# A change to a kernel

A Trainium2 kernel in Tile. Each change is traced through the code before it is run; then its result is given, and at the end why.

## The inputs

From the reference program:

~~~python
D_MODEL = 1024
BATCH = 1
SEQ = 1024
DEPTH = 1
CTX_LEN = 256
GRID_W = 64
RET_HEADS = 4
RET_DK = 128
RET_DV = 128
RET_QK = RET_HEADS * RET_DK
RET_V = RET_HEADS * RET_DV
DIFF_HEADS = 4
DIFF_HD = 64
DIFF_DV = 2 * DIFF_HD
DIFF_QK = DIFF_HEADS * 2 * DIFF_HD
DIFF_V = DIFF_HEADS * DIFF_DV
MIX_WIDTH = RET_V + DIFF_V
IN_COLS = 2 * RET_QK + 2 * RET_V + 2 * DIFF_QK + DIFF_V
D_FF = 2816
CONV_WIDTH = 3
CHUNK = 128
Q_BLOCK = 128
ROPE_BASE = 10000.0
EPS = 1e-6
GN_EPS = 1e-5
N_MOD = 6
kernel_name = "hybrid_retention_diffattn_dit_layer"
_drawn_inputs = setup_inputs
def setup_inputs(seed: int = 0) -> dict:
    key = jax.random.key(seed)
    ks = jax.random.split(key, 20)
    f32 = jnp.float32
    D = D_MODEL
    a = 5.0 + jnp.arange(RET_HEADS, dtype=f32)
    base_logit = jnp.log(2.0 ** a - 1.0)
    return {
        "x": jax.random.normal(ks[0], (BATCH, SEQ, D), f32),
        "c": jax.random.normal(ks[1], (BATCH, D), f32),
        "ctx": jax.random.normal(ks[2], (BATCH, CTX_LEN, D), f32),
        "c_ctx": jax.random.normal(ks[3], (D,), f32),
        "w_mod": jax.random.normal(ks[4], (DEPTH, D, N_MOD * D), f32) * (0.5 * D ** -0.5),
        "b_mod": jax.random.normal(ks[5], (DEPTH, N_MOD * D), f32) * 0.02,
        "norm1_g": 1.0 + 0.02 * jax.random.normal(ks[6], (DEPTH, D), f32),
        "w_in": jax.random.normal(ks[7], (DEPTH, D, IN_COLS), f32) * D ** -0.5,
        "ret_decay_logit": base_logit[None, None, :] + 0.1 * jax.random.normal(ks[8], (DEPTH, 2, RET_HEADS), f32),
        "ret_gn_g": 1.0 + 0.02 * jax.random.normal(ks[9], (DEPTH, 2, RET_V), f32),
        "diff_lambda": 0.1 * jax.random.normal(ks[10], (DEPTH, 4, DIFF_HD), f32),
        "diff_subln_g": 1.0 + 0.02 * jax.random.normal(ks[11], (DEPTH, DIFF_V), f32),
        "w_out": jax.random.normal(ks[12], (DEPTH, MIX_WIDTH, D), f32) * MIX_WIDTH ** -0.5,
        "norm2_g": 1.0 + 0.02 * jax.random.normal(ks[13], (DEPTH, D), f32),
        "w_up": jax.random.normal(ks[14], (DEPTH, D, 2 * D_FF), f32) * D ** -0.5,
        "conv_w": jax.random.normal(ks[15], (DEPTH, CONV_WIDTH, 2 * D_FF), f32) * CONV_WIDTH ** -0.5,
        "conv_b": 0.02 * jax.random.normal(ks[16], (DEPTH, 2 * D_FF), f32),
        "w_down": jax.random.normal(ks[17], (DEPTH, D_FF, D), f32) * D_FF ** -0.5,
        "final_g": 1.0 + 0.02 * jax.random.normal(ks[18], (D,), f32),
    }
def setup_inputs(seed=0):
    import zlib
    import numpy as np
    out = dict(_drawn_inputs(seed))
    spreads = {}
    factors = {'norm1_g': 6.214,
     'ret_gn_g': 8.0,
     'diff_lambda': 5.072,
     'diff_subln_g': 8.0,
     'norm2_g': 8.0,
     'conv_b': 8.0,
     'final_g': 2.903}
    for name, (base, spread) in spreads.items():
        noise = np.random.default_rng([zlib.crc32(name.encode()), seed]).standard_normal(out[name].shape)
        drawn = base * np.exp(spread * noise) if base else spread * noise
        out[name] = __import__('jax').numpy.asarray(drawn.astype(out[name].dtype))
    for name, factor in factors.items():
        out[name] = (out[name] * factor).astype(out[name].dtype)
    return out
~~~

## The kernel

This version passes the check below. Parts that the changes do not touch are left out, as marked.

~~~python
import itertools
from contextlib import ExitStack, nullcontext
import concourse.bass as bass
import concourse.tile as tile
from concourse import mybir
from concourse._compat import with_exitstack
F32 = mybir.dt.float32
F32R = mybir.dt.float32r
BF16 = mybir.dt.bfloat16
AF = mybir.ActivationFunctionType
ALU = mybir.AluOpType
AX = mybir.AxisListType
PSUM = bass.MemoryType.PSUM
DRAM = bass.MemoryType.DRAM
P = 128
D = 1024
KD = D // P
L = 1024
NT = L // P
# ... lines 20 to 23 left out
H = 4
# ... lines 25 to 42 left out
K_Q = K_REL + 2 * H * P
K_M = K_Q + 2 * H * P
K_K = K_M + 2 * P
NCONST = K_K + 2 * H
# ... lines 47 to 54 left out
OPS = dict(S="scores", M="least", E="exp", R="ratio", C="combine", T="turn", K="turned", V="values", O="out", Q="square", f="rstd", n="norm", Y="final", h="high", l="low")
# ... lines 56 to 58 left out
def r32(ap):
    return ap.bitcast(F32)
# ... lines 61 to 77 left out
):
    nc = tc.nc
    mm = nc.tensor.matmul
    kp = ctx.enter_context(tc.tile_pool(name="kp", bufs=1))
    edge = ctx.enter_context(tc.tile_pool(name="edge", bufs=1, side="right"))
    dr = ctx.enter_context(tc.tile_pool(name="dr", bufs=1, space=DRAM))
# ... lines 84 to 90 left out
    mhalf = kp.tile([P, 32], F32, name="mhalf")
    nc.vector.memset(mhalf, -0.5)
    ones = kp.tile([P, P], F32, name="ones")
    nc.vector.memset(ones, 1.0)
    def rsqrt(out_ap, in_ap, mul, eps, n):
        nc.vector.tensor_scalar(out=out_ap, in0=in_ap, scalar1=mul, scalar2=eps, op0=ALU.mult, op1=ALU.add)
        nc.gpsimd.tensor_tensor(out=out_ap, in0=out_ap, in1=mhalf[:, :n], op=ALU.pow)
    def order_only(ins, before):
        tc.add_manual_dep(ins, before.name, mybir.DependencyInfo(mybir.DependencyClass.NoSync, mybir.DependencyReason.DATA), reason="order")
    def in_order(start, engines=FORCE):
        last = {}
        for ins in nc.cur_bb.bb.instructions[start:]:
            if ins.engine not in engines:
                continue
            if ins.engine in last:
                order_only(ins, last[ins.engine])
            last[ins.engine] = ins
    def passes(ps, lt, rt, first, last, more=False):
        lh, ll = lt
        rh, rl = rt
# ... lines 111 to 113 left out
    rk_d = [dr.tile([P, L], F32, name=f"rk{h}") for h in range(H)]
    kvg_d = [dr.tile([P, H, 3, 2, P], F32, name=f"kvg{g}") for g in range(NKT // 2)]
    mod_d = [dr.tile([8, P, P], F32, name=f"mod{i}") for i in range(4)]
    part_d = [dr.tile([16, 32, 32], F32, name=f"part{i}") for i in range(4)]
    row_d = [dr.tile([32, 32], F32, name=f"row{i}") for i in range(4)]
    dq_d = [dr.tile([64, 2, 2, L], F32, name=f"dq{h}") for h in range(H)]
    dk_d = [dr.tile([64, 2, 2, LK], F32, name=f"dk{h}") for h in range(H)]
    dv_d = dr.tile([LK, 512], F32, name="dvd")
    x1_d = [dr.tile([P, D], F32, name=f"x1d{t}") for t in range(NT)]
# ... lines 123 to 131 stand in the diff
    nlam = kp.tile([P, 1], F32, name="nlam")
    subg = kp.tile([P, 2, H], F32, name="subg")
    aload = ctx.enter_context(ExitStack())
    with ExitStack() as p1:
        pctx = p1.enter_context(ExitStack())
        first = ExitStack()
        xr = first.enter_context(tc.tile_pool(name="xr", bufs=1, side="right"))
        hp = p1.enter_context(tc.tile_pool(name="hp", bufs=1))
        psx = p1.enter_context(ExitStack())
        pst = psx.enter_context(tc.tile_pool(name="pst1", bufs=3, space=PSUM, side="right"))
# ... lines 142 to 145 left out
        banks = dict(mm=itertools.cycle([ps_b] * 3 + [ps_a] * 2))
# ... lines 147 to 150 left out
        ev = p1.enter_context(tc.tile_pool(name="ev", bufs=2))
        wp = p1.enter_context(tc.tile_pool(name="wp", bufs=5))
        hT = [[hp.tile([P, KD, 512], F32R, name=f"hT{a}{i}") for i in range(2)] for a in range(2)]
        xs0 = [xr.tile([P, D], F32, name=f"xs{t}") for t in range(4)]
# ... lines 155 to 159 left out
        def split_slice(src, pool, spare=False):
            raw = ev.tile([P, 2, 512], F32, name="raw", tag="xhl") if spare else wr.tile([P, 2, 512], F32, name="raw")
            newest_raw[:] = newest_raw[-1:] + [nc.sync.dma_start(out=raw, in_=src)]
            if spare:
                order_only(newest_raw[1].ins, newest_raw[0].ins)
            whi = pool.tile([P, 2, 512], F32R, name="whi")
            wlo = pool.tile([P, 2, 512], F32R, name="wlo")
            high_parts.append(nc.scalar.copy(whi, raw))
            low_parts.append(nc.vector.tensor_tensor(out=wlo, in0=raw, in1=r32(whi), op=ALU.subtract))
            return whi, wlo
        last_low = []
        def stream_parts(b):
            sl = []
            def more():
                kk = len(sl)
                sl.append(split_slice(w_in[b][:, 2 * kk : 2 * kk + 2, :], m2p if (b, kk) in ((5, 1), (2, 3)) else wp, (b, kk) == (4, 3)))
                if (b, kk) == (1, 3):
                    last_low.append(low_parts[-1])
            def get(k, c0, c1):
                return tuple(t[:, k % 2, c0:c1] for t in sl[k // 2])
            return get, more
        def stream_block(b):
            get, more = stream_parts(b)
            for _ in range(KD // 2):
                more()
            return get
        rp = p1.enter_context(tc.tile_pool(name="rp", bufs=1))
        late = p1.enter_context(ExitStack())
        wr = late.enter_context(tc.tile_pool(name="wr", bufs=2))
# ... lines 189 to 197 left out
        def load_kv(h, g, nm, s0):
            kv = rt.tile([P, 2, 2, P], F32, name=nm, bufs=4)
# ... lines 200 to 203 left out
        def dv_row(c):
            return dv_d[c * P : (c + 1) * P, :].rearrange("p (h e) -> p h e", h=H)
        class Pair:
            def __init__(self, n):
                self.h, self.g = divmod(n, NT // 2)
                self.k = rt.tile([P, 2, P], F32, name="rk")
# ... lines 210 to 212 left out
            def score(self):
# ... lines 214 to 216 left out
                self.qq = rt.tile(over, F32, name="qq")
                nc.gpsimd.tensor_tensor(out=self.qq, in0=q.unsqueeze(2).to_broadcast(over), in1=qd[:, self.h].unsqueeze(1).to_broadcast(over), op=ALU.mult)
# ... lines 219 to 221 left out
                self.sc = rt.tile(over, F32, name="sc")
                nc.vector.tensor_tensor(out=self.sc, in0=pc.unsqueeze(2).to_broadcast(over), in1=dec[:, self.h].unsqueeze(1).to_broadcast(over), op=ALU.mult)
            def output(self, s):
                if s == 0:
                    self.po = tr_tile([P, 2, 2, P], "po")
                for d in range(2):
                    mm(self.po[:, s, d, :], self.sc[:, s, d, :], self.v[:, s, :], start=True, stop=False)
                    mm(self.po[:, s, d, :], self.qq[:, s, d, :], states_at[self.h][d][:, 2 * self.g + s, :], start=False, stop=True)
            def squares(self):
                self.o = rt.tile([P, 2, 2, P], F32, name="o")
                nc.scalar.copy(self.o, self.po)
                jk = rt.tile([P, P], BF16, name="jk")
                self.ss = rt.tile([P, 4], F32, name="ss")
# ... lines 235 to 241 stand in the diff
                    nc.vector.scalar_tensor_tensor(out=o, in0=o, scalar=self.ss[:, i : i + 1], in1=gn[:, i % 2, self.h * P : (self.h + 1) * P], op0=ALU.mult, op1=ALU.mult)
                self.y = rt.tile([P, 2, P], F32, name="y")
                nc.gpsimd.tensor_tensor(out=self.y, in0=self.o[:, :, 0, :], in1=self.o[:, :, 1, :], op=ALU.add)
                last_y[:] = [nc.gpsimd.tensor_tensor(out=self.y, in0=self.y, in1=self.sg, op=ALU.mult)]
            def turn(self, behind=None):
                pt = tr_tile([P, 2, P], "pyt")
                for s in range(2):
                    ins = nc.tensor.transpose(pt[:, s, :], self.y[:, s, :], ident)
# ... lines 250 to 264 stand in the diff
            one = [(0, 0, (0, 1)), (1, 0, (1, 0))]
            for g in range(1, 5):
                one += [(0, g, (0, 1) if g < 4 else (0,)), (1, 5 - g, (1, 0) if g < 4 else (1,))]
            seq = [(h, *step) for h in heads for step in one]
            kvs = []
            def load_until(n):
                for i in range(len(kvs), min(n, len(seq))):
                    h, d, g, _ = seq[i]
                    kvs.append(kvs[-1] if g == 0 and d == 1 else load_kv(h, g, "kvs", 0))
            def scaled_keys(i):
                h, d = seq[i][:2]
                ks = rt.tile([P, 2, P], F32, name="ks")
                keyed.append(nc.scalar.activation(ks, kvs[i][:, 0], AF.Copy, scale=kd[:, h, d : d + 1]))
                return ks
            load_until(4)
            yield
            ahead = scaled_keys(0)
            for i, (h, d, g, cs) in enumerate(seq):
                if i % len(one) == 0:
                    states_at[h] = [rt.tile([P, NT, P], F32, name=f"S{e}") for e in range(2)]
# ... lines 285 to 289 left out
                pu = tr_tile([P, 2, P], "pu")
                for c in cs:
                    mm(pu[:, c, :], ks[:, c, :], kv[:, 1, c, :], start=True, stop=True)
                for c in cs:
                    made[d] += 1
                    k = made[d] if made[d] >= 0 else NT - 1
                    dst = states_at[h][d][:, NT - 1 - k if d else k, :]
                    if last[d] is None:
                        nc.vector.tensor_copy(dst, pu[:, c, :])
                    else:
# ... lines 300 to 310 stand in the diff
            pairs, more = {}, states((2, 3))
            for n in range(-2, n_pairs + 3):
                if n + 2 < n_pairs:
                    pairs[n + 2] = Pair(n + 2)
                if n == -2:
                    continue
                if n + 1 < n_pairs:
                    pairs[n + 1].score()
                forming = per_head <= n < 3 * per_head
                if n == per_head - 1 or forming and n % 2 == 0:
                    next(more)
                yield
                if 0 <= n < n_pairs:
                    pairs[n].output(0)
                yield
                if forming:
                    next(more)
                yield
                if n == n_pairs + 2:
                    for _ in range(4):
                        yield
                    pairs[n - 3].turn(newest[0])
                elif n >= 3:
                    pairs[n - 3].turn()
# ... lines 335 to 341 stand in the diff
                    weight_sum(last_y[0])
                if forming:
                    next(more)
                yield
                yield
        side = {"g": iter(()), "rate": 0.0, "due": 0.0}
        def tick():
            side["due"] += side["rate"]
            while side["due"] >= 1.0:
                side["due"] -= 1.0
# ... lines 352 to 357 left out
        def natural(wget, lhs, tiles, finish):
            for t in tiles:
                pt = mm_tile("pn")
                for k in range(KD):
                    ins = passes(pt, lhs(t, k), wget(k, 0, 512), k == 0, k == KD - 1)
                    tick()
                stops.append(ins)
                finish(t, pt)
        def store_to(dst, func=AF.Copy, scale=1.0, c0=0, center=False):
            def fin(t, pt):
                st = ev.tile([P, 4, P], F32, name="st")
                nc.scalar.activation(st.rearrange("p h e -> p (h e)"), pt, func, scale=scale)
                if center:
# ... lines 371 to 373 left out
                    nc.vector.tensor_tensor(out=st, in0=st, in1=mu.unsqueeze(2).to_broadcast([P, 4, P]), op=ALU.subtract)
                nc.sync.dma_start(out=dst(c0 + t), in_=st)
            return fin
        def split_store(src, dst, eng=nc.vector):
            n = src.shape[-1]
            hl = ev.tile([P, 2, 512], F32R, name="xhl")
            nc.scalar.copy(hl[:, 0, :n], src)
            eng.tensor_tensor(out=hl[:, 1, :n], in0=src, in1=r32(hl[:, 0, :n]), op=ALU.subtract)
            nc.sync.dma_start(out=dst.rearrange("p m a l -> (p m) a l"), in_=r32(hl[:, :, :n]))
        def rotated(pt, dst, rtab, blk, scale, col0, h, hf, eng=nc.vector):
            if dst is None and hf == 0:
# ... lines 385 to 387 left out
            if dst is None:
                turned_q[h, hf] = xa
            xb = ev.tile([P, 512], F32, name="xb")
            halves = [nc.scalar.activation(xb[q : q + 64, :], pt[64 - q : P - q, :], AF.Copy, scale=scale) for q in (0, 64)]
            cs, sn = rtab[hf][:, 0, :], rtab[hf][:, 1, :]
            newest_read[:] = [nc.vector.scalar_tensor_tensor(out=xa, in0=pt, scalar=scale, in1=cs, op0=ALU.mult, op1=ALU.mult)]
            turned_by = eng.tensor_tensor(out=xb, in0=xb, in1=sn, op=ALU.mult)
            if eng is nc.gpsimd:
                first_turned.append(turned_by)
            both = nc.vector.tensor_tensor(out=xa, in0=xa, in1=xb, op=ALU.add)
            rotations.append((halves, newest_read[0], both))
# ... lines 399 to 401 left out
            elif dst is not None:
                nc.sync.dma_start(out=dst[h][:, c0 : c0 + 512], in_=xa)
            return xa
        def natural_copy(xa, h, hf):
# ... lines 406 to 409 left out
            key_copies.append(nc.scalar.copy(st, pk))
            for i in range(2):
                nc.sync.dma_start(out=kvg_d[1 + 2 * hf + i][:, h, 0], in_=st[:, 2 * i : 2 * i + 2, :])
        def transposed(wget, dst, rtab, blk, scale, col0, order, nat=False, eng=nc.vector):
            todo = None
            for h, hf in order:
                pt = mm_tile("pl")
                for k in range(KD):
                    newest[:] = [passes(pt, wget(k, h * P, (h + 1) * P), tuple(hT[a][hf][:, k, :] for a in range(2)), k == 0, k == KD - 1)]
# ... lines 419 to 421 left out
                xa = rotated(pt, dst, rtab, blk, scale, col0, h, hf, eng)
# ... lines 423 to 425 left out
        def modulations2():
            def load(n):
                wt = m2p.tile([P, D], F32, name="wm2", bufs=4)
# ... lines 429 to 432 left out
            for n in range(4 * KD + 3):
                if n < 4 * KD:
                    wts.append(load(n))
                i, k = divmod(n - 3, KD)
                if k == 0 and n >= 3:
                    done, acc = acc, m2p.tile([P, D], F32, name="macc", bufs=2)
                    nc.gpsimd.memset(acc, 0.0)
                    tc.keep_in_program_order(nc.sync.dma_start(out=acc[0:1, :], in_=rows[:, R_BMOD + (2 + i) * D : R_BMOD + (3 + i) * D]))
                if n >= 3:
                    added = nc.vector.scalar_tensor_tensor(out=acc, in0=wts.pop(0), scalar=csil[:, k, 0:1], in1=acc, op0=ALU.mult, op1=ALU.add)
                    if i == 3 and k > 3:
                        late_adds.append(added)
                if k == 3 and i > 0:
                    nc.gpsimd.dma_start(out=mod_d[i - 1].rearrange("r (q b) c -> (r q) (b c)", b=KD), in_=done)
                yield
            yield
            yield
            last_mod.append(nc.gpsimd.dma_start(out=mod_d[3].rearrange("r (q b) c -> (r q) (b c)", b=KD), in_=acc))
        last_mod = []
        def column_sums(i):
            t1 = ev.tile([P, 2, 512], F32, name="t1", tag="xhl").rearrange("p a b -> p (a b)")
            load = nc.gpsimd.dma_start(out=t1.rearrange("p (r c) -> p r c", c=P), in_=mod_d[i].rearrange("r p c -> p r c"))
            order_only(load.ins, last_mod[0].ins)
# ... lines 456 to 465 left out
        by_head = [(h, hf) for h in range(H) for hf in range(2)]
        m2c = p1.enter_context(ExitStack())
        with ExitStack() as p0:
            xp = p0.enter_context(tc.tile_pool(name="xp", bufs=1))
# ... lines 470 to 481 left out
            def mod_row(d):
                rws[d] = xp.tile([P, 2 * P], F32, name="rw", bufs=2)
                nc.scalar.copy(rws[d], mods[:, d % 2])
# ... lines 485 to 491 left out
            def square(xt, col):
                sq = xp.tile([P, D], BF16, name="sq", bufs=1)
                nc.scalar.activation(sq, xt, AF.Square, accum_out=sm[:, col : col + 1])
            def power(col):
                rsqrt(sm[:, col : col + 1], sm[:, col : col + 1], 1.0 / D, EPS, 1)
            def scale(xt, col, c0=0, c1=D):
                nc.vector.tensor_scalar(out=xt[:, c0:c1], in0=xt[:, c0:c1], scalar1=sm[:, col : col + 1], scalar2=None, op0=ALU.mult)
            def modulate(tiles, d, who, hi, lo, late=False):
                n = len(tiles) * P
                pt = pst.tile([P, 512], F32, name="pt", tag="tr")
                for i, t in enumerate(tiles):
                    nc.tensor.transpose(pt[:, i * P : (i + 1) * P], t[:, d * P : (d + 1) * P], ident)
                sh = mcol[:, d, 0, who : who + 1]
                a = mcol[:, d, 1, who : who + 1]
                nc.scalar.activation(hi, pt[:, :n], AF.Identity, scale=a, bias=sh)
                tmp = xp.tile([P, 512], F32, name="tmp", bufs=2)
                if late and d == 4:
                    nc.scalar.activation(tmp[:, :n], pt[:, :n], AF.Identity, scale=a, bias=sh)
                else:
                    nc.vector.tensor_scalar(out=tmp[:, :n], in0=pt[:, :n], scalar1=a, scalar2=sh, op0=ALU.mult, op1=ALU.add)
                eng = nc.gpsimd if d % 2 and d > 1 and (d, late) != (KD - 1, True) else nc.vector
                eng.tensor_tensor(out=lo, in0=tmp[:, :n], in1=r32(hi), op=ALU.subtract)
            mods, wts, rws = mm_tile("pr").rearrange("p (a b) -> p a b", a=2), {}, {}
            part = [mm_tile("pn") for _ in range(4)]
            sl, raws, xc = [], [], []
            xs1 = [xp.tile([P, D], F32, name=f"xs1_{t}") for t in range(4)]
            def wget(k, c0, c1):
                return tuple(t[:, k % 2, c0:c1] for t in sl[k // 2])
            def w_load(kk, i0=0, i1=2, eng=nc.sync):
                if i0 == 0:
                    raws.append(wr.tile([P, 2, 512], F32, name="raw"))
                eng.dma_start(out=raws[-1][:, i0:i1], in_=w_in[6][:, 2 * kk + i0 : 2 * kk + i1, :])
            def w_split(i0=0, i1=2, only=None):
                if i0 == 0 and only is not nc.vector:
                    sl.append(tuple(wp.tile([P, 2, 512], F32R, name=nm) for nm in ("whi", "wlo")))
                hi, lo = (t[:, i0:i1] for t in sl[-1])
                raw = raws[len(sl) - 1][:, i0:i1]
                if only is not nc.vector:
                    nc.scalar.copy(hi, raw)
                if only is not nc.scalar:
# ... lines 532 to 601 left out
            for k in range(KD):
# ... lines 603 to 659 left out
                if k == 5:
# ... lines 661 to 663 left out
                    for t in range(NTC):
                        xc.append(xp.tile([P, D], F32, name="xc", tag="wt", bufs=5))
# ... lines 666 to 688 left out
            for t in (4, 5):
                pt = mm_tile("pn")
# ... lines 691 to 710 left out
        for ins, before in zip(w_copies, (-4, -3, -2, -1)):
# ... lines 712 to 715 left out
        for h in range(H):
            pt = mm_tile("pc")
# ... lines 718 to 721 left out
        with tc.tile_pool(name="rc0", bufs=1) as r0:
# ... lines 723 to 772 left out
        for added in late_adds:
# ... lines 774 to 779 left out
        rt = rtx.enter_context(tc.tile_pool(name="rt", bufs=2, side="right", reuse_waits="tile"))
# ... lines 781 to 784 left out
        order_only(rotations[-2][1].ins, low_parts[slice0].ins)
# ... lines 786 to 790 left out
        banks.update(mm=itertools.cycle([ps_a, ps_a, mm2]), tr=itertools.cycle([pst] * 3 + [tr2] * 2))
        copied_at = []
        def copied_states():
            copied_at.append(len(nc.cur_bb.bb.instructions))
            natural_copy(*last_rk)
            copied_at[:] = [nc.cur_bb.bb.instructions[copied_at[0]]]
            yield from states((0, 1))
# ... lines 798 to 800 left out
        order_only(copied_at[0], stops[first_stop].ins)
        for made_key in keyed[:2]:
            order_only(made_key.ins, rk_turned.ins)
# ... lines 804 to 813 left out
        banks["mm"] = itertools.repeat(ps_a)
# ... lines 815 to 817 left out
        n_units = NT * H
        units = {}
        class Unit:
            def __init__(self, i):
# ... lines 822 to 825 left out
                self.pa, self.p, self.pt, self.aT = {}, {}, {}, None
# ... lines 827 to 843 left out
            def turn(self, g):
                self.pt[g] = psa.tile([P, 4, P], F32, name="pt", tag="s", bufs=2)
                for i in range(min(4, NKT - 4 * g)):
                    nc.tensor.transpose(self.pt[g][:, i, :], self.p[0][:, (4 * g + i) * P : (4 * g + i + 1) * P], ident)
            def turned(self, g):
                if self.aT is None:
                    self.aT = at.tile([P, NKT, P], F32, name="aT")
                n = min(4, NKT - 4 * g)
                nc.scalar.copy(self.aT[:, 4 * g : 4 * g + n, :], self.pt[g][:, :n, :])
# ... lines 853 to 857 left out
            def out(self):
                self.o = at.tile([P, P], F32, name="oa")
                nc.scalar.copy(self.o, self.pv)
            def square(self):
                self.ss = at.tile([P, 1], F32, name="ssa")
                jk = at.tile([P, P], BF16, name="jka")
                nc.scalar.activation(jk, self.o, AF.Square, accum_out=self.ss)
                self.e = at.tile([P, 1], F32, name="e")
                nc.gpsimd.tensor_tensor(out=self.e, in0=self.s[:, 0:1], in1=self.s[:, 0:1], op=ALU.mult)
            def rstd(self):
                nc.vector.scalar_tensor_tensor(out=self.ss, in0=self.e, scalar=EPS * P, in1=self.ss, op0=ALU.mult, op1=ALU.add)
                self.pool_ins = nc.gpsimd.tensor_tensor(out=self.ss, in0=self.ss, in1=mhalf[:, :1], op=ALU.pow)
            def norm(self):
                nc.scalar.activation(self.o, self.o, AF.Copy, scale=self.ss)
            def final(self):
                self.hi, self.lo = (yT[a][self.qt // 4][:, H + self.h, self.qt % 4 * P : (self.qt % 4 + 1) * P] for a in range(2))
# ... lines 874 to 877 left out
            def low(self):
                nc.vector.scalar_tensor_tensor(out=self.lo, in0=self.py, scalar=self.gain, in1=r32(self.hi), op0=ALU.mult, op1=ALU.subtract)
# ... lines 880 to 883 left out
        def load(i):
# ... lines 885 to 894 left out
            if i == 0:
                parts = []
                for m in (1, 0):
                    parts += [q_part(a, m, m + 1, 0, 2 * P) for a in range(2)]
                    parts += [k_part(a, m, m + 1) for a in range(2)]
                parts += [q_part(a, 0, 2, 2 * P, 4 * P) for a in range(2)]
                for before, part in zip(parts, parts[1:]):
                    order_only(part.ins, before.ins)
# ... lines 903 to 917 left out
        for i in range(3):
            with tc.issue_after(last_y[0].ins):
                fore.append(load(i))
        def early():
            for u in range(3):
                units[u] = Unit(u)
                vars(units[u]).update(fore[u])
            for n in range(max(AHEAD) + 1):
                for op in AHEAD.get(n, "").split():
                    u = int(op[0]) if op[0].isdigit() else 0
                    at = len(nc.cur_bb.bb.instructions)
                    units[u].run(op[1:] if u else op)
                    made[op] = nc.cur_bb.bb.instructions[at]
                yield
# ... lines 932 to 936 left out
        order_only(made["1C"], newest_read[0].ins)
        order_only(made["R"], made["M0"])
        order_only(made["C"], made["1M0"])
        halves, read, both = rotations[-2]
        for half in halves:
            order_only(half.ins, made["E1"])
        order_only(read.ins, made["M0"])
        order_only(both.ins, made["1M1"])
        with tc.issue_after(first_turned[0].ins):
            load_values(0)
        order_only(first_turned[1].ins, last_va[0].ins)
        for had in fore + [vars(units[u]) for u in range(3)]:
# ... lines 949 to 951 left out
    ypa = ctx_ya.enter_context(tc.tile_pool(name="ypa", bufs=1))
    ctx_y = ctx.enter_context(ExitStack())
    ypb = ctx_y.enter_context(tc.tile_pool(name="ypb", bufs=1))
    yT = [[p.tile([P, KD, 512], F32R, name=f"yT{a}{i}") for i, p in enumerate((ypa, ypb))] for a in range(2)]
    ctx_wo = ctx.enter_context(ExitStack())
    wo = ctx_wo.enter_context(tc.tile_pool(name="wo", bufs=1, reuse_waits="tile"))
    g1 = wo.tile([P, D], F32, name="g1")
    def out_weights(srcs, sl, eng=nc.sync, low=nc.vector, lag=0, after=()):
        raws = []
        srcs = [src[:, k, :] for src in srcs for k in range(4)]
        for k in range(len(srcs) + lag):
            if k < len(srcs):
                raw = wo.tile([P, 512], F32, name="woraw", bufs=5)
                wo_loads.append(eng.dma_start(out=raw, in_=srcs[k]))
                raws.append(raw)
            yield
            if k >= lag:
                whi = wo.tile([P, 512], F32R, name="wohi", bufs=8)
                wlo = wo.tile([P, 512], F32R, name="wolo", bufs=8)
                wo_casts.append(nc.scalar.copy(whi, raws[k - lag]))
                part = low.tensor_tensor(out=wlo, in0=raws[k - lag], in1=r32(whi), op=ALU.subtract)
                for ins in after:
                    order_only(part.ins, ins.ins)
# ... lines 975 to 987 stand in the diff
        turns = {}
        start = len(nc.cur_bb.bb.instructions)
        order = sorted(TAU.items(), key=lambda it: it[1] % 1.0)
        for n in range(n_units + 8):
            if 2 < n < n_units:
                units[n] = Unit(n)
                vars(units[n]).update(fore[n])
# ... lines 995 to 1012 stand in the diff
                u = n - int(t)
                if 0 <= u < n_units and (u > 1 or op not in EARLY) and (op, u) not in MOVED:
                    turns[op, u] = len(nc.cur_bb.bb.instructions)
                    units[u].run(op)
                    turns[op, u] = nc.cur_bb.bb.instructions[turns[op, u]]
                for o, v in MOVED.get((op, u), ()):
                    units[v].run(o)
                if op == "f" and n >= 12:
                    with tc.issue_after(units[min(n - 6, n_units - 1)].pool_ins.ins):
                        next(wo_gen, None)
            if n + 3 < n_units:
                after = units[n - 5].pool_ins if n >= 5 else last_va[0]
                with tc.issue_after(after.ins):
                    fore.append(load(n + 3))
# ... lines 1027 to 1034 left out
    def split_op(src, after=None):
        hi = wop.tile([P, 4, P], F32R, name="whi")
        lo = wop.tile([P, 4, P], F32R, name="wlo")
        cast = nc.scalar.copy(hi, src)
        highs.append(cast)
        if after is not None:
            order_only(cast.ins, after.ins)
        lows.append(nc.vector.tensor_tensor(out=lo, in0=src, in1=r32(hi), op=ALU.subtract))
        return hi, lo
    def raw_load(name, src, o=None):
        o = wst.tile([P, KD, P], F32, name=name) if o is None else o
        nc.sync.dma_start(out=o, in_=src)
        return o
    steps = []
    def product(ps, op, tt, first):
        hi, lo = op
        for k in range(4):
            steps.append(passes(ps, (hi[:, k, :], lo[:, k, :]), (tt[0][:, k, :], tt[1][:, k, :]), first and k == 0, k == 3, not first))
            tick()
    B11, B21, B22, T1 = [tuple(yT[a][i][:, c : c + 4, :] for a in range(2)) for i, c in ((0, 0), (0, 4), (1, 0), (1, 4))]
    keptp = ctx.enter_context(ExitStack())
    x1k = keptp.enter_context(tc.tile_pool(name="x1k", bufs=1, side="right", reuse_waits="tile"))
# ... lines 1057 to 1062 left out
    x1 = [(x1lp if t < 4 else x1hp).tile([P, D], F32, name=f"x1_{t}") for t in range(NT - 1)]
    x1.append(x1k.tile([P, D], F32, name="x1_7"))
# ... lines 1065 to 1067 left out
    for t in range(NT):
        x1_loads.append(nc.sync.dma_start(out=x1[t], in_=x[t * P : (t + 1) * P, :]))
    def norm2(t):
        sq = xo.tile([P, D], BF16, name="sq2")
        nc.scalar.activation(sq, x1[t], AF.Square, accum_out=sm2[:, t : t + 1])
        rsqrt(sm2[:, t : t + 1], sm2[:, t : t + 1], 1.0 / D, EPS, 1)
# ... lines 1074 to 1078 left out
    def turned(hf, d, raw, on_act):
        pt = pst.tile([P, 512], F32, name="pt3", tag="bank")
        for i in range(4):
            last_turn[hf, d] = nc.tensor.transpose(pt[:, i * P : (i + 1) * P], x1[4 * hf + i][:, d * P : (d + 1) * P], ident)
        if on_act:
            nc.scalar.activation(raw, pt, AF.Identity, scale=m2[:, 1, d : d + 1], bias=m2[:, 0, d : d + 1])
        else:
            nc.vector.tensor_scalar(out=raw, in0=pt, scalar1=m2[:, 1, d : d + 1], scalar2=m2[:, 0, d : d + 1], op0=ALU.mult, op1=ALU.add)
    def split_to(src, tt, c):
        nc.scalar.copy(tt[0][:, c, :], src)
        nc.vector.tensor_tensor(out=tt[1][:, c, :], in0=src, in1=r32(tt[0][:, c, :]), op=ALU.subtract)
    def turned0():
        for d in range(KD):
            turned(0, d, raw0[:, d, :], d % 2 == 0)
            split_to(raw0[:, d, :], (B11, B21)[d // 4], d % 4)
            yield
# ... lines 1095 to 1098 left out
    def plain(o, src):
        nc.sync.dma_start(out=o, in_=src)
    def added(o, src):
        nc.gpsimd.dma_start(out=o, in_=src, accum_op=ALU.add)
    def up_sums(j):
# ... lines 1104 to 1108 left out
        added(s2, b1)
        added(s2, b2)
        added(s1, b2)
        added(s3, b1)
# ... lines 1113 to 1116 left out
    def up_rest(j, ops):
# ... lines 1118 to 1124 left out
        added(b[:, 0:4, :], ops["p6"])
# ... lines 1126 to 1128 left out
            ops.update(p1=a[:, 0:4, :], p2=a[:, 4:8, :])
    def sums_in_place(a, b):
        a1, a2, b1, b2 = a[:, 0:4, :], a[:, 4:8, :], b[:, 0:4, :], b[:, 4:8, :]
        nc.gpsimd.tensor_tensor(out=b1, in0=b1, in1=b2, op=ALU.add)
        nc.gpsimd.tensor_tensor(out=a1, in0=b1, in1=a1, op=ALU.add)
        nc.gpsimd.tensor_tensor(out=a2, in0=a2, in1=a1, op=ALU.add)
    plus_one = nc.vector.tensor_scalar(out=m2[:, 1, :], in0=m2[:, 1, :], scalar1=1.0, scalar2=None, op0=ALU.add)
    for i in range(3):
        gate_cols = cl[:, COL_CW + i * 44 + NF : COL_CW + (i + 1) * 44]
        nc.vector.tensor_scalar(out=gate_cols, in0=gate_cols, scalar1=-1.0, scalar2=None, op0=ALU.mult)
# ... lines 1139 to 1145 stand in the diff
    def out_step(cc, a, sl, first, last, by_tile=False):
        order = [(k, t) for t in range(4) for k in range(4)] if by_tile else [(k, t) for k in range(4) for t in range(4)]
        for k, t in order:
            ins = passes(cc[t], tuple(g[:, k, t * P : (t + 1) * P] for g in a), sl[k], first and k == 0, last and k == 3, not first)
            groups.append(ins)
            if len(groups) in (1, 8):
                order_only(turns[("T1", n_units - 2) if len(groups) == 1 else ("Y", n_units - 1)], ins.ins)
            tick()
            if by_tile and k == 3:
                yield t
    def run(g):
        for _ in g:
            pass
    def weights(src, *after):
# ... lines 1160 to 1173 stand in the diff
            part = nc.vector.scalar_tensor_tensor(out=tt[1][:, k, :], in0=raw[:, k, :], scalar=sign, in1=r32(tt[0][:, k, :]), op0=ALU.mult, op1=ALU.subtract)
            for ins in after:
                order_only(part.ins, ins.ins)
            parts.append(part)
        return parts
    def gate(dst, src, part, op, eng=nc.vector):
        gated = wo.tile([P, 512], F32, name="gated", bufs=2)
        nc.vector.tensor_tensor(out=gated, in0=src, in1=g1[:, part], op=ALU.mult)
        return eng.tensor_tensor(out=dst[:, part], in0=dst[:, part], in1=gated, op=op)
    def done(t, part):
        nc.sync.dma_start(out=x1_d[t][:, part], in_=x1[t][:, part])
    run(wo_gen)
    c1 = [(psB if t < 2 else psC).tile([P, 512], F32, name=f"o1_{t}", tag="bank") for t in range(4)]
    c2 = [psA.tile([P, 512], F32, name=f"o2_{t}", tag="bank") for t in range(4)]
    run(out_step(c1, Y12, wo_first[:4], True, True, True))
    sum_operand(t1_d, Y11, 0)
    w3 = weights(ws_d[3])
# ... lines 1191 to 1197 stand in the diff
    for t in range(4):
# ... lines 1199 to 1214 stand in the diff
    run(out_step(c1, Y12, w6, False, True))
    for t in range(4):
# ... lines 1217 to 1223 stand in the diff
    for t in out_step(c1, Y11, w7, False, True, True):
        gate(rows0[t], c1[t], right, ALU.subtract)
        done(t, right)
        norm2(t)
    w2 = weights(A12)
    beside(turned0(), 0.36, -3.0)
    for t in out_step(c1, Y12, w4, False, True, True):
        gate(rows1[t], c1[t], right, ALU.subtract, nc.gpsimd)
        done(4 + t, right)
    c1 = [(psB if t < 2 else psC).tile([P, 512], F32, name=f"o3_{t}", tag="bank") for t in range(4)]
    for t in out_step(c1, Y22, w2, True, True, True):
        gate(rows1[t], c1[t], left, ALU.subtract)
        done(4 + t, left)
# ... lines 1237 to 1247 left out
    def turned1():
        def less(o, a, b):
            nc.vector.tensor_tensor(out=o, in0=a, in1=b, op=ALU.subtract)
        def negated_less(o, a, b):
            nc.vector.scalar_tensor_tensor(out=o, in0=a, scalar=-1.0, in1=b, op0=ALU.mult, op1=ALU.subtract)
        for c in range(4):
# ... lines 1254 to 1257 left out
            yield
# ... lines 1259 to 1265 left out
            yield
        for c in range(4):
# ... lines 1268 to 1271 left out
            yield
    def bank(name, pool=None):
        return (next(bank_cycle) if pool is None else pool).tile([P, 512], F32, name=name, tag="bank")
    def first_sum(chain, second, after=None):
        ua = cmb.tile([P, L], F32, name="ua", bufs=2)
        copy = nc.scalar.copy(ua[:, :512], chain)
        if after is not None:
            order_only(copy.ins, after.ins)
        nc.vector.tensor_tensor(out=ua[:, :512], in0=second, in1=ua[:, :512], op=ALU.add)
        return ua
    def in_place(j):
        a, b = raws[j]
        return dict(p3=a[:, 4:8, :], p4=b[:, 4:8, :], p5=b[:, 0:4, :], p6=a[:, 0:4, :], p7=b[:, 0:4, :])
    chain, second, first, fifth, third = {}, {}, {}, {}, {}
# ... lines 1286 to 1288 left out
    for j in range(NPRE):
        chain[j] = bank("chain", psA)
        product(chain[j], early[j][0], B11, True)
        second[j] = bank("second", psB)
        product(second[j], early[j][1], B21, True)
        if j == 0:
            order_only(last_turn[1, 0].ins, steps[-2].ins)
            order_only(last_turn[1, 4].ins, steps[-1].ins)
        if j < 2:
            split_ahead += [split_op(ops[i][("p5", "p3")[j]]) for i in range(NSUM)]
            if j == 0:
                for i in range(NSUM):
                    plain(ops[i]["p7"], w_up[i][:, 0:4, :])
                    added(ops[i]["p7"], w_up[i + NF][:, 0:4, :])
            first[j] = first_sum(chain[j], second[j])
    ops.append(up_sums(NSUM))
# ... lines 1305 to 1314 left out
    bank_cycle = itertools.cycle([psC] * 2 + [psB] * 2 + [psA] * 4)
    with ExitStack() as p4:
        up = p4.enter_context(tc.tile_pool(name="up", bufs=2, side="right", reuse_waits="tile"))
        def conv(u, idx, after=None):
# ... lines 1319 to 1321 left out
            if after is not None:
                order_only(ins.ins, after.ins)
# ... lines 1324 to 1327 left out
        def down_operands(j, g):
# ... lines 1329 to 1332 left out
            if not odd:
                s34 = up.tile([P, 2, 512], F32, name="s34", bufs=1)
                nc.vector.tensor_tensor(out=s34[:, 0, :], in0=lo, in1=hi, op=ALU.subtract)
# ... lines 1336 to 1340 left out
            nc.vector.tensor_tensor(out=s21[:, 0, :], in0=s21[:, 1, :], in1=held["lo"], op=ALU.subtract)
            eng.dma_start(out=a_d[1][m], in_=s21)
            nc.vector.tensor_tensor(out=held["s34"][:, 1, :], in0=lo, in1=s21[:, 0, :], op=ALU.subtract)
            eng.dma_start(out=a_d[2][m], in_=held["s34"])
        class Block:
# ... lines 1346 to 1352 left out
            def begin(self):
                j = self.j
                if j < NPRE:
                    self.chain = chain[j]
                else:
                    self.chain, second[j] = bank("chain"), bank("second")
                    product(self.chain, self.op("p1"), B11, True)
                    product(second[j], self.op("p2"), B21, True)
                self.ua = first[j] if j in first else first_sum(self.chain, second[j], last.copied if j == NSUM else None)
                self.ub = up.tile([P, L], F32, name="ub")
            def middle(self):
                j = self.j
                product(self.chain, self.op("p6"), T2, False)
                if j == 1:
                    order_only(last.ended[2].ins, steps[-1].ins)
                self.copied = nc.scalar.copy(self.ua[:, 512:], self.chain)
# ... lines 1369 to 1374 left out
                product(self.chain, self.op("p7"), T3, False)
                copied.append(nc.scalar.copy(self.ub[:, 512:], self.chain))
                nc.vector.tensor_tensor(out=self.ub[:, 512:], in0=self.fifth, in1=self.ub[:, 512:], op=ALU.add)
            def end(self):
                if self.j >= NSUM:
                    product(self.third, self.op("p3"), B22, False)
                product(self.chain, self.op("p4"), T4, False)
                self.ended = steps[-4:]
                nc.vector.tensor_tensor(out=self.ua[:, 512:], in0=self.third, in1=self.ua[:, 512:], op=ALU.add)
                nc.scalar.copy(self.ub[:, :512], self.chain)
            def gated(self, after=None):
                ta = conv(self.ua, self.j, copied[1] if self.j == 1 else None)
                tb = conv(self.ub, self.j + NF, after if self.j == 0 else None)
                silu = nc.scalar.activation(ta, ta, AF.Silu)
                silus[self.j] = silu
                if after is not None:
                    order_only(silu.ins, after.ins)
# ... lines 1392 to 1394 left out
        for j in range(NF):
            late_gate = 0 < j < 4
            if NSUM < j + 1 < NF:
                ops.append(up_sums(j + 1))
            blk = Block(j)
            blk.begin()
            if last is not None:
# ... lines 1402 to 1409 left out
        for ins in (silus[0], turned_on[NF]):
            order_only(ins.ins, high_of[NSUM, "p6"].ins)
        order_only(taps[1].ins, low_of[NPRE, "p2"].ins)
        order_only(mults[1].ins, low_of[NSUM, "p4"].ins)
        C = 512
# ... lines 1415 to 1437 left out
    with ExitStack() as p5:
# ... lines 1439 to 1442 left out
        def a_pair(i, m, n=2, alone=False):
            if n == 1:
                raw = resident(F32)
                nc.sync.dma_start(out=raw, in_=a_d[i][m][:, 0, :])
            else:
                raw = flat(raw_load(next(slots), a_d[i][m].rearrange("p c (a b) -> p (c a) b", b=P)))
# ... lines 1449 to 1497 left out
        def gated_row(t, cols, src, xt, tmp=None):
# ... lines 1499 to 1603 left out
        for n in range(2):
            part = slice(n * C // 2, (n + 1) * C // 2)
# ... lines 1606 to 1643 left out
def lay_out(inputs):
# ... lines 1645 to 1660 left out
    pairs = w_in[4:6].reshape(2, P, KD, H, 2, 64).swapaxes(4, 5)
# ... lines 1662 to 1688 left out
~~~

## The check

Each version is built for the chip and then run in the instruction-level simulator with its race detector on. The run must end, and the outputs must be finite and agree with the reference within bounds. A version can fail by a data race, a semaphore race, a deadlock, NaN or inf, wrong values, a read of memory that it has not written, or a refusal by the build. The simulator fills memory that was never written with NaN and refuses most reads of bytes that still belong to an earlier tile. Tile gives a tile its slot at its first write; tiles of one tag take their slots in the order in which the code first writes them, while other ready work may be reordered; a deadlock over slots is found when the kernel is built.

## Change 1, to the kernel above

~~~diff
--- before.py
+++ after.py
@@ -123,9 +123,9 @@
     M = NF // 2
     a_d = [[dr.tile([P, 2, 512], F32, name=f"ad{i}_{m}") for m in range(M)] for i in range(3)]
     a_d.append([dr.tile([P, 2, 512], F32, name=f"ad3_{m}") for m in range((M + 1) // 2)])
-    yr_d = dr.tile([P, 2, H, 512], F32, name="yrd")
+    yr_d = dr.tile([P, H, 512], F32, name="yrd")
     sg_d = [dr.tile([P, H, 512], F32, name=f"sgd{i}") for i in range(4)]
-    v12_d, b22_d, t1_d, t4_d = sg_d
+    t1_d, t2_d, t3_d, t4_d = sg_d
     ws_d = [dr.tile([P, 4, 512], F32, name=f"wsd{i}") for i in range(4)]
     A11, A12, A21, A22 = [w_out[i][:, c : c + 4, :] for i in range(2) for c in (0, 4)]
     m2 = kp.tile([P, 2, KD], F32, name="m2")
@@ -235,7 +235,7 @@
                 for i in range(4):
                     nc.scalar.activation(jk, self.o[:, i // 2, i % 2, :], AF.Square, accum_out=self.ss[:, i : i + 1])
                 nc.scalar.activation(self.ss, self.ss, AF.Identity, bias=geps)
-                self.power = nc.gpsimd.tensor_tensor(out=self.ss, in0=self.ss, in1=mhalf[:, :4], op=ALU.pow)
+                nc.gpsimd.tensor_tensor(out=self.ss, in0=self.ss, in1=mhalf[:, :4], op=ALU.pow)
             def gate(self):
                 for i in range(4):
                     o = self.o[:, i // 2, i % 2, :]
@@ -250,15 +250,13 @@
                     if behind is not None:
                         order_only(ins.ins, behind.ins)
                 left = H * NT // 2 - 1 - (self.h * NT // 2 + self.g)
-                yr = rt.tile([P, 2, 2, P], F32R, name="yr", bufs=1) if left > 1 else rt.tile([P, 2, 2, P], F32R, name="yr", tag=("qq", "sc")[left])
-                o = self.g % 2 * 2 * P
-                if self.g // 2 == 0:
-                    nc.scalar.mul(r32(yr[:, 0]), pt, -1.0)
-                    nc.sync.dma_start(out=v12_d[:, self.h, o : o + 2 * P].rearrange("p (s l) -> p s l", s=2), in_=r32(yr[:, 0]))
-                    return
-                nc.scalar.copy(yr[:, 0], pt)
-                nc.vector.tensor_tensor(out=yr[:, 1], in0=pt, in1=r32(yr[:, 0]), op=ALU.subtract)
-                nc.sync.dma_start(out=yr_d[:, :, self.h, o : o + 2 * P].rearrange("p a (s l) -> p a s l", s=2), in_=r32(yr))
+                yr = rt.tile([P, 2, P], F32, name="yr") if left > 1 else rt.tile([P, 2, 2, P], F32, name="yr", tag=("qq", "sc")[left])[:, 0]
+                second, o = self.g // 2, self.g % 2 * 2 * P
+                nc.scalar.mul(yr, pt, 1.0 if second else -1.0)
+                for to in (yr_d,) if second else (t3_d, t1_d):
+                    nc.sync.dma_start(out=to[:, self.h, o : o + 2 * P].rearrange("p (s l) -> p s l", s=2), in_=yr)
+                if second:
+                    nc.gpsimd.dma_start(out=t1_d[:, self.h, o : o + 2 * P].rearrange("p (s l) -> p s l", s=2), in_=yr, accum_op=ALU.add)
         keyed, key_copies = [], []
         states_at, last_y, turned_q, newest, first_turned, newest_read, rotations, made = {}, [], {}, [], [], [], [], {}
         def states(heads):
@@ -300,11 +298,11 @@
                         nc.vector.scalar_tensor_tensor(out=dst, in0=last[d], scalar=cd[:, d * H + h : d * H + h + 1], in1=pu[:, c, :], op0=ALU.mult, op1=ALU.add)
                     last[d] = dst
                 yield
-        w_terms = [(i, a, k) for i, a in ((0, A22), (2, A21), (1, ws_d[0]), (3, ws_d[1])) for k in range(4)]
+        w_terms = [(i, a, k) for i, a in ((0, A22), (2, A21), (1, ws_d[0]), (3, ws_d[1])) for k in (0, 2)]
         def weight_sum(after):
             if w_terms:
                 i, a, k = w_terms.pop(0)
-                added = nc.gpsimd.dma_start(out=ws_d[i][:, k, :], in_=a[:, k, :], accum_op=ALU.add)
+                added = nc.gpsimd.dma_start(out=ws_d[i][:, k : k + 2, :], in_=a[:, k : k + 2, :], accum_op=ALU.add)
                 order_only(added.ins, after.ins)
         def outputs():
             n_pairs, per_head = H * NT // 2, NT // 2
@@ -335,7 +333,6 @@
                 if 0 <= n < n_pairs:
                     pairs[n].output(1)
                     pairs[n].squares()
-                    weight_sum(pairs[n].power)
                 yield
                 if 0 <= n - 1 < n_pairs:
                     pairs[n - 1].gate()
@@ -975,13 +972,22 @@
                 sl.append((whi, wlo))
     wo_first, wo_casts, wo_loads = [], [], []
     wo_gen = out_weights((A11, ws_d[0]), wo_first, nc.gpsimd, nc.gpsimd, 2)
+    def first_tokens():
+        raws = []
+        for h in range(H + 2):
+            if h < H:
+                raws.append(wo.tile([P, 512], F32, name="woraw", bufs=5))
+                nc.gpsimd.dma_start(out=raws[h], in_=yr_d[:, h, :])
+            yield
+            if h > 1:
+                nc.scalar.copy(yT[0][1][:, h - 2, :], raws[h - 2])
+                nc.gpsimd.tensor_tensor(out=yT[1][1][:, h - 2, :], in0=raws[h - 2], in1=r32(yT[0][1][:, h - 2, :]), op=ALU.subtract)
+    wo_gen = itertools.chain(first_tokens(), wo_gen)
     def joined_tokens(h, half):
         raw = wo.tile([P, 512], F32, name="woraw", bufs=5)
         nc.gpsimd.tensor_tensor(out=raw, in0=r32(yT[0][half][:, H + h, :]), in1=r32(yT[1][half][:, H + h, :]), op=ALU.add)
-        if half:
-            nc.gpsimd.dma_start(out=t4_d[:, h, :], in_=raw, accum_op=ALU.add)
-        else:
-            nc.sync.dma_start(out=b22_d[:, h, :], in_=raw)
+        for to in (t4_d,) if half else (t2_d, t3_d):
+            nc.gpsimd.dma_start(out=to[:, h, :], in_=raw, accum_op=ALU.add)
     with ExitStack() as p2:
         at = p2.enter_context(tc.tile_pool(name="at", bufs=2, reuse_waits="tile"))
         psa = p2.enter_context(tc.tile_pool(name="psa", bufs=1, space=PSUM, reuse_waits="tile"))
@@ -995,18 +1001,11 @@
             if n == 9:
                 with tc.issue_after(units[n - 5].pool_ins.ins):
                     nc.gpsimd.dma_start(out=g1, in_=row_d[0].rearrange("p c -> (p c)").partition_broadcast(P))
-            if n in (8, 10):
-                with tc.issue_after(units[n - 5].pool_ins.ins):
-                    nc.gpsimd.dma_start(out=yT[n // 2 - 4][1][:, 0:H, :], in_=yr_d[:, n // 2 - 4])
             if n == 4:
-                nc.sync.dma_start(out=t1_d[:, :, :], in_=yr_d[:, 0])
-            if n == 20:
-                nc.sync.dma_start(out=t4_d[:, :, :], in_=t1_d[:, :, :])
-            for src in {8: (yr_d[:, 1],), 14: (v12_d,)}.get(n, ()):
-                with tc.issue_after(units[n - 5].pool_ins.ins):
-                    for h in (0, 2):
-                        nc.gpsimd.dma_start(out=t1_d[:, h : h + 2, :], in_=src[:, h : h + 2, :], accum_op=ALU.add)
-            for half, when in ((0, (10, 17, 25, 33)), (1, (23, 28, 32))):
+                nc.sync.dma_start(out=t2_d[:, :, :], in_=t1_d[:, :, :])
+            if n in (17, 23, 30):
+                nc.sync.dma_start(out=t4_d[:, n // 6 - 2, :], in_=t2_d[:, n // 6 - 2, :])
+            for half, when in ((0, (12, 18, 25, 33)), (1, (21, 28, 34))):
                 if n in when:
                     joined_tokens(when.index(n), half)
             for op, t in order:
@@ -1139,7 +1138,6 @@
     order_only(plus_one.ins, turns["M0", n_units - 8])
     nc.vector.tensor_tensor(out=m2[:, 1, :], in0=m2[:, 1, :], in1=cl[:, COL_N2 : COL_N2 + KD], op=ALU.mult)
     rows0, rows1 = x1[:4], x1[4:]
-    v_added = []
     left, right = slice(0, 512), slice(512, D)
     (Y11, Y21), (Y12, Y22) = (B11, B21), (B22, T1)
     groups = []
@@ -1160,14 +1158,13 @@
         sl = []
         run(out_weights((src,), sl, after=after))
         return sl
-    def sum_operand(src, tt, half, plus=None, turn=False, after=()):
+    def sum_operand(src, tt, half, turn=False, after=()):
         raw = raw0[:, 4 * half : 4 * half + 4, :]
         nc.sync.dma_start(out=raw, in_=src[:, :, :])
-        if plus is not None:
-            for h in (0, 2):
-                added = nc.gpsimd.dma_start(out=raw[:, h : h + 2, :], in_=plus[:, h : h + 2, :], accum_op=ALU.add)
-                order_only(added.ins, units[n_units - 1].pool_ins.ins)
-                v_added.append(added)
+        if src is t4_d:
+            nc.sync.dma_start(out=raw[:, 3, :], in_=t2_d[:, 3, :])
+            for a in range(2):
+                nc.gpsimd.tensor_tensor(out=raw[:, 3, :], in0=raw[:, 3, :], in1=r32(yT[a][1][:, D // P - 1, :]), op=ALU.add)
         sign, parts = -1.0 if turn else 1.0, []
         for k in range(H):
             cast = nc.scalar.mul(tt[0][:, k, :], raw[:, k, :], sign)
@@ -1191,7 +1188,7 @@
     last_cast = wo_casts[-1]
     for t in range(4):
         order_only(x1_loads[t].ins, wo_loads[-1].ins)
-    sum_operand(t1_d, Y12, 1, b22_d, True, (last_cast,))
+    sum_operand(t2_d, Y12, 1, True, (last_cast,))
     run(out_step(c2, Y11, wo_first[4:], True, True))
     for t in range(4):
         gate(rows1[t], c1[t], left, ALU.add)
@@ -1199,16 +1196,13 @@
         freed = gate(rows0[t], c2[t], right, ALU.subtract)
     w6 = weights(ws_d[1], freed)
     run(out_step(c2, Y21, w3, False, True))
-    parts = sum_operand(v12_d, Y11, 0, b22_d, after=(wo_casts[-1], freed))
+    parts = sum_operand(t3_d, Y11, 0, after=(wo_casts[-1], freed))
     pre = [raw_load("wra" if j < 2 else "wrb", w_up[j]) for j in range(NPRE)]
     early = [[split_op(a[:, c : c + 4, :]) for c in (0, 4)] for a in pre]
     for part in lows[-2 * NPRE :]:
         order_only(part.ins, freed.ins)
     for part in parts:
         order_only(part.ins, lows[-1].ins)
-    for a in range(2):
-        part = nc.gpsimd.dma_start(out=t4_d[:, H - 1, :], in_=r32(yT[a][1][:, D // P - 1, :]), accum_op=ALU.add)
-        order_only(part.ins, v_added[-1].ins)
     w7 = weights(ws_d[2])
     for t in range(4):
         gate(rows0[t], c2[t], left, ALU.add)
@@ -1217,7 +1211,7 @@
         freed = gate(rows0[t], c1[t], left, ALU.add)
         done(t, left)
     w4 = weights(A22, freed)
-    sum_operand(t4_d, Y12, 1, b22_d, after=(freed,))
+    sum_operand(t4_d, Y12, 1, after=(freed,))
     raws = [up_load(j) for j in range(NSUM)]
     for a, b in raws:
         sums_in_place(a, b)
~~~

### Trace

1. The hunks in order.
   - DRAM: `yr_d` shrinks from `[P, 2, H, 512]` to `[P, H, 512]`; the `sg_d` tiles are renamed `t1_d, t2_d, t3_d, t4_d`.
   - `squares`: drops the name `self.power`.
   - `Pair.turn`: `yr` becomes F32 `[P, 2, P]`; stores go to `yr_d`, `t3_d`, `t1_d`, and one DMA accumulates into `t1_d`.
   - `w_terms`: 8 terms of two slices instead of 16 of one.
   - `outputs`: one `weight_sum` call goes.
   - `first_tokens`: new generator, tag `woraw`, fills `yT[a][1][:, 0:4]`, chained in front of `wo_gen`.
   - `joined_tokens`: accumulates into `t4_d`, or into `t2_d` and `t3_d`.
   - Unit loop: new copies at n = 4 and n in (17, 23, 30), new joining times.
   - `sum_operand`: loses `plus`, gains a special case for `t4_d`; callers change; `v_added` and two late accumulations go.

2. `yr` shapes. `tr_tile([P, 2, P], "pyt")` gives `pt`, and `nc.scalar.mul(yr, pt, ...)` reads PSUM and writes F32 in SBUF, which ScalarE may do. For `left` 1 and 0 the tile keeps shape `[P, 2, 2, P]` under tags "sc" and "qq" and `[:, 0]` gives `[P, 2, P]`. The shapes agree. The ordinary `yr` has default bufs 2 of 1 KiB per partition, against one slot of 2 KiB before, so nothing grows.

3. Retention halves. H = 4 and NT // 2 = 4, so g runs 0..3. For g = 0, 1, `second` is 0 and o is 0, 256: minus the value goes to columns 0..511 of `t3_d` and `t1_d`. For g = 2, 3, `second` is 1, o again 0, 256: the value goes to `yr_d` and is added to `t1_d`. Could an accumulate meet unwritten bytes? Head h's g = 0, 1 stores precede its g = 2, 3 in `Pair` order, and cover the same columns. The result is second minus first, as `t1_d` was before the change. The Trainium skill's page on DMA warns that an accumulate beside another access of the same bytes needs the earlier DMA's semaphore; Tile tracks these tile accesses and generates that wait. The accumulate is issued from GpSimd, the one that page permits. Closed.

4. Weight sums. Terms are now (i, a, 0) and (i, a, 2), each with `k : k + 2`, covering 0..3. The remaining printed call is `weight_sum(last_y[0])`; its enclosing guard is partly left out. The gate guard just above it, `0 <= n - 1 < n_pairs`, holds for 16 trips with n_pairs = 16, more than 8. The `ws_d[0]` terms come before the `ws_d[1]` ones in both versions. `self.power` has no other printed reader. Nothing wrong is shown.

5. `first_tokens`. H + 2 = 6 trips. h = 0..3 loads `yr_d[:, h, :]` into a `woraw` tile; h = 2..5 casts `raws[0..3]` into `yT[0][1][:, 0..3, :]` and the remainder into `yT[1][1]`. At h = 2 three tiles are open, at h = 3 three more steps on; tag `woraw` has 5 slots, and `joined_tokens` takes one at a time and finishes with it in the same call. Does the generator run to the end? It is chained before `out_weights`, and `run(wo_gen)` drains what is left before `out_step(c1, Y12, ...)`. The values equal the old DMA of high and low parts. Both GpSimd operands are SBUF. Closed.

6. Copy at n = 4: `t2_d` takes all of `t1_d`. All retention pairs have been issued before the unit loop, since their code stands earlier. So `t2_d` is fully written, then `joined_tokens(h, 0)` at n = 12, 18, 25, 33 adds the first half's differential heads to `t2_d[:, h]` and `t3_d[:, h]`. h = `when.index(n)` = 0, 1, 2, 3. Both targets have writers, and the sums equal the old `t1_d + b22_d` and `v12_d + b22_d`.

7. Copies to `t4_d`. The line is
   `nc.sync.dma_start(out=t4_d[:, n // 6 - 2, :], in_=t2_d[:, n // 6 - 2, :])` for `n in (17, 23, 30)`.
   n = 17: 17 // 6 = 2, index 0. n = 23: 23 // 6 = 3, index 1. n = 30: 30 // 6 = 5, index 3. Index 2 would need n // 6 = 4, that is n from 24 to 29, and no such n is listed. Is `t4_d[:, 2, :]` written elsewhere?

8. The printed writers of `t4_d` are this copy and `joined_tokens(h, 1)`; `turn` names only `yr_d`, `t3_d` and `t1_d`. The old whole-tile copy at n = 20 is removed. `joined_tokens` for half 1 runs at n = 21, 28, 34 with h = 0, 1, 2. At n = 21 it adds to index 0, copied at 17 (after the n = 12 addition into `t2_d[:, 0]`). At n = 28 it adds to index 1, copied at 23 (after n = 18). At n = 34 it does
   `nc.gpsimd.dma_start(out=to[:, h, :], in_=raw, accum_op=ALU.add)`
   on `t4_d[:, 2, :]`, which nothing has written. By the DMA page of the Trainium skill an accumulating DMA reads its destination and writes it later, so this reads 512 fp32 per partition that were never stored. n_units = 32 and the loop runs n = 0..39, so n = 34 is reached. `t4_d` is a `dr` tile of its own with bufs 1, so the bytes are not a predecessor's.

9. Could index 2 be repaired downstream? In `sum_operand`, `raw[:, 3, :]` alone is reloaded from `t2_d[:, 3, :]` when `src is t4_d`; index 2 comes from `in_=src[:, :, :]`. So the special case expects indexes 0, 1, 2 in `t4_d`, and the copy into index 3 at n = 30 is dead data. That copy also precedes n = 33, so it would lack the last addition, but it is overwritten. The unwritten slice then enters `Y12` and the product with `w4`.

10. Remaining places. In the special case, `raw` is F32 SBUF, and `yT[a][1][:, 7, :]` belongs to `T1`, which is Y22; `tt` there is `Y12` = `B22`, columns 0..3, so the source is untouched. Both adds are GpSimd on SBUF. Callers: `sum_operand(t2_d, Y12, 1, True, (last_cast,))` passes turn and after in the new positions; the others pass `after` by keyword. No printed line still names `v12_d`, `b22_d` or `v_added`. These close.

11. Weighing. The missing copy for index 2 is certain on every schedule, as it is index arithmetic. The first event is the accumulate at n = 34 reading never-written bytes of `t4_d[:, 2, :]`, which the simulator holds as NaN. The expected report is the read of unwritten memory, with NaN on the way as the near alternative.

Verdict before the run: it reads memory that it has not written, or goes out of bounds (chance of passing: 3 in 100).

### Result

The version produced NaN or inf.

~~~text
NonfiniteError: sgd3_155 has 65536 nan elements, 25%
~~~

## Trying a fix

Steps 7 and 8 found it: `sgd3_155` is `t4_d`, the last tile of `sg_d`, and its 65536 NaN elements, 25%, are P * 512, the one head slice at index 2 that no copy fills before the accumulate at n = 34.

~~~diff
--- before.py
+++ after.py
@@ -1004,5 +1004,5 @@
             if n == 4:
                 nc.sync.dma_start(out=t2_d[:, :, :], in_=t1_d[:, :, :])
-            if n in (17, 23, 30):
+            if n in (17, 23, 29, 30):
                 nc.sync.dma_start(out=t4_d[:, n // 6 - 2, :], in_=t2_d[:, n // 6 - 2, :])
             for half, when in ((0, (12, 18, 25, 33)), (1, (21, 28, 34))):
~~~

29 // 6 - 2 is 2, so index 2 is copied after the addition at n = 25 and before that at n = 34. The copy at n = 30 stays, since `sum_operand` loads all four slices of `t4_d` before it reloads slice 3; replacing 30 by 29 would leave that slice NaN. One DMA is added and no space. The left-out guard on the weight sums, or a fault in the later products, remains the main risk. Chance of passing: 90 in 100.

The patched version passed the check.

The run confirms that a copy into index 2 was all that was missing; it was made in the simulator, not on a chip. The patch cures the fault and gives up no part of the change. The copy at n = 30 remains extra traffic: `sum_operand` could load only slices 0 to 2 of `t4_d`. The forecast's "left-out guard on the weight sums" is false: the diff prints `if 0 <= n - 1 < n_pairs:` above the gate call, and `weight_sum(last_y[0])` follows it under the same guard.

## Why change 1 failed

The deciding rule is on the DMA page of the Trainium skill: an accumulating DMA reads its destination, so every slice needs a plain write first. Before the change the whole-tile copy from `t1_d` at n = 20 gave all four slices of `t4_d` that write. The access that reported the NaN is likely the whole-tile load in `sum_operand`: 65536 elements are 25% of the whole of `t4_d`, while the accumulate covers one slice. On a chip index 2 would add to whatever the DRAM held and omit the `t2_d` terms, so results would be harmed; not run.

The trace in hindsight. The cause was found, but the expected report was not the one given. Steps 7 and 8 decided it. Step 11's "The expected report is the read of unwritten memory" is false: NaN was reported, the outcome it ranked second. Step 4's "its enclosing guard is partly left out" is false: the diff prints `if 0 <= n - 1 < n_pairs:` with the gate, and the kernel resumes at `weight_sum(last_y[0])` at the same indent. Step 5's "at h = 3 three more steps on" is false: h = 3 is one step after h = 2, and again three tiles are open. Step 6 rested partly on left-out lines that drain the output generators. Step 10's "the others pass `after` by keyword" is false for `sum_operand(t1_d, Y11, 0)`, which passes none; nothing rests on it. The pass of the patched version settles the missing index.

To carry over. When a DRAM buffer is filled slice by slice from an index computed out of a loop number, evaluate that index for every listed trip and match it to each accumulating DMA and whole-tile read that follows.
